# A change to a kernel

A Trainium2 kernel in raw Bass. Each change is traced through the code before it is run; then its result is given, and at the end why.

## The inputs

From the reference program:

~~~python
D_MODEL = 1024
BATCH = 1
SEQ = 256
DEPTH = 2
CTX_LEN = 256
GRID_W = 64
N_EVEN = (DEPTH + 1) // 2
N_ODD = DEPTH // 2
DEEPNORM_ALPHA = (2.0 * DEPTH) ** 0.25
DEEPNORM_BETA = (8.0 * DEPTH) ** -0.25
LN_EPS = 1e-5
RMS_EPS = 1e-6
N_MOD = 9
D_FF = 2816
MACARON_WEIGHT = 0.5
GDN_HEADS = 4
GDN_HEAD_DIM = 128
GDN_WIDTH = GDN_HEADS * GDN_HEAD_DIM
GDN_CONV = 5
GDN_CHUNK = 64
CONV_CH = D_MODEL // 2
CONV_WIDTH = 31
EVEN_SPLITS = (3 * GDN_WIDTH, 4 * GDN_WIDTH, 4 * GDN_WIDTH + 4 * GDN_HEADS)
EVEN_IN = 4 * GDN_WIDTH + 4 * GDN_HEADS + 2 * CONV_CH
EVEN_OUT = GDN_WIDTH + CONV_CH
ATT_HEADS = 8
ATT_KV_HEADS = 2
ATT_GROUP = ATT_HEADS // ATT_KV_HEADS
ATT_HEAD_DIM = 128
ATT_BLOCK = 128
ROPE_THETA = 10000.0
ODD_IN = (ATT_HEADS + 2 * ATT_KV_HEADS) * ATT_HEAD_DIM
ODD_OUT = ATT_HEADS * ATT_HEAD_DIM
HEAD_DIM = 64
A_HEADS = 8
B_HEADS = 8
M_HEADS = 4
M_HEAD_DIM = 128
BRANCH_WIDTH = 512
N_BRANCH = 3
MOBA_BLOCK = 256
MOBA_TOPK = 3
IDX_HEADS = 8
IDX_DIM = 64
def setup_inputs(seed=0):
    out = dict(first_inputs(seed))
    for name, value in second_inputs(seed + 1).items():
        if name != "x":
            out[name + "_2"] = value
    return out
def setup_inputs(seed=0):
    import zlib
    import numpy as np
    out = dict(_drawn_inputs(seed))
    spreads = {}
    factors = {'ctx': 4.92,
     'ada_b': 4.662,
     'gdn_a_log': 4.968,
     'gdn_dt_bias': 3.319,
     'gdn_out_norm': 8.0,
     'cf_dw_bias': 8.0,
     'cf_ln_g': 8.0,
     'cf_ln_b': 8.0,
     'attn_q_norm': 8.0,
     'attn_k_norm': 8.0,
     'norm_g_2': 4.277,
     'mem_norm_g_2': 8.0,
     'final_g_2': 2.722}
    for name, (base, spread) in spreads.items():
        noise = np.random.default_rng([zlib.crc32(name.encode()), seed]).standard_normal(out[name].shape)
        drawn = base * np.exp(spread * noise) if base else spread * noise
        out[name] = __import__('jax').numpy.asarray(drawn.astype(out[name].dtype))
    for name, factor in factors.items():
        out[name] = (out[name] * factor).astype(out[name].dtype)
    return out
~~~

## The kernel

This version passes the check below. Parts that the changes do not touch are left out, as marked.

~~~python
from contextlib import ExitStack
import numpy as np
import concourse.bass as bass
from concourse import mybir
F32 = mybir.dt.float32
F32R = mybir.dt.float32r
ALU = mybir.AluOpType
ACTF = mybir.ActivationFunctionType
AXX = mybir.AxisListType.X
MUL, ADD, SUB = ALU.mult, ALU.add, ALU.subtract
D, T, L = 1024, 512, 256
KD = D // 128
# ... lines 13 to 15 left out
CH = 1024
# ... lines 17 to 19 left out
HC = CH // 2
# ... lines 21 to 24 left out
OFF2 = [sum(IN2[:i]) for i in range(len(IN2))]
# ... lines 26 to 63 left out
def constant_list():
# ... lines 65 to 102 left out
    C, S, R = np.ones((128, L)), np.zeros((128, L)), np.zeros((128, 128))
# ... lines 104 to 140 left out
    def sig(self, *key, by=None, also=None, n=1):
        name = by or SEMAPHORE.get(key[0], key[0])
        self.total[name] = self.total.get(name, 0) + n
        for k in (key, also):
            if k:
                self.at[k] = (name, self.total[name])
        return self.sems.get(name), n
# ... lines 148 to 164 left out
        for key in steps:
# ... lines 166 to 168 left out
        self.bufs, self.free, self.i = bufs, [[] for _ in bufs], -1
    def get(self):
        n = len(self.bufs)
        self.i = next(i % n for i in range(self.i + 1, self.i + 1 + n) if self.free[i % n] is not None)
        free, self.free[self.i] = self.free[self.i], None
        return self.bufs[self.i], free, self.i
    def give(self, i, *steps):
        self.free[i] = list(steps)
def halves(n):
    return [(0, 0, 256), (1, 256, 512)] if n == T else [(0, 0, n)]
def build(nc, nch, W, PRM, CST, XT, MT, OUT, stage="all"):
    ctx = ExitStack()
    with ctx:
# ... lines 182 to 185 left out
        X = sb("X", KD * T)
# ... lines 187 to 197 left out
        arow = sb("arow", 1024)
# ... lines 199 to 205 left out
        def P(name, a=0, b=None):
            t, o, w = at[name]
            return t[:, o + a:o + (w if b is None else b)]
        def B(a, n):
            return big[:, a:a + n]
        def R(a, n):
            return bigr[:, a:a + n]
# ... lines 213 to 219 left out
        MX = [X[:, k * T + 256:(k + 1) * T] for k in range(KD)]
# ... lines 221 to 225 left out
        V = [B(8192 + i * 512, 512) for i in range(4)]
# ... lines 227 to 238 left out
        S = [B(18672 + d * 512, 512) for d in range(2)]
# ... lines 240 to 259 left out
        sig, done = signals.sig, signals.done
        tiles, side, ends, kinds, split_halves, split_at = [], [], set(), [], [], {}
# ... lines 262 to 268 stand in the diff
            ga, ba = sm(8), sm(8)
# ... lines 270 to 276 stand in the diff
            def take(recipe, n=128, raw=False):
                if pos["off"] + n > HC or raw != pos["raw"]:
                    pos["h"] += 1
                    pos["off"], pos["raw"] = 0, raw
                    if pos["h"] % 2 == 0 and pos["h"]:
                        yield "load", pos["h"] // 2 + NSLOT - 1
# ... lines 283 to 288 stand in the diff
                pos["off"] += n
                return h, off, n, (h, off) in ends
            def splits_ahead():
                h = pos["h"]
                while pos["s"] < len(split_halves):
                    nxt = split_halves[pos["s"]]
                    before = split_halves[pos["s"] - NSPL] if pos["s"] >= NSPL else -1
# ... lines 296 to 303 stand in the diff
                old, later[:] = list(later), []
# ... lines 305 to 311 left out
            def advance(gen):
                for s in gen:
                    if s is CUT:
                        return
                    yield s
                if gen in gens:
                    gens.remove(gen)
            def pump(n=1):
                for _ in range(n):
                    if gens:
                        yield from advance(gens[0])
# ... lines 323 to 326 left out
            def linear(key, w, src, n):
                bank, free, bi = banks.get()
                for k, (hi, lo, need) in enumerate(src):
                    tile = yield from take(w(k))
                    yield "linear", key, bank, free, k, len(src), tile, (hi, lo), need, n
                    if k % 4 == 1 and trickle:
                        yield trickle.pop(0)
# ... lines 334 to 353 stand in the diff
                both = [banks.get() for _ in range(len(xs))]
                for k in range(KD):
                    tile = yield from take([(name, idx, 128 * k, 128, c0, w, 0)], w)
# ... lines 357 to 363 left out
            def dual(raw, hi, lo, need, eng="pool"):
                u = new()
                yield "dual", u, raw, hi, lo, need, eng
                return "dlo", u
# ... lines 368 to 384 left out
            def root_spread(n, c):
                u, b, bi, col, cfree, ci = c
                r = yield from spread(n, col[:, 8:8 + n // 128], [("inv", u)])
                cols_.give(ci, r[1])
                return r
            class Sums:
# ... lines 391 to 397 left out
                def add(self, ap, need, last=False):
# ... lines 399 to 409 left out
                    if self.both:
# ... lines 411 to 423 stand in the diff
                    yield "colsum", us, bs, [(accS, self.s)], n, sfree
                    yield from fill(1)
                    c = yield from columns(n, [(accQ, self.q)])
                    u, b, bi, col, cfree, ci = c
                    pos["colsum"] = ("colsum", u)
                    yield "moments", u, us, bs, b, col, nb, count, cfree
                    banks.give(si, ("ln_mean", u))
                    banks.give(bi, ("ln_var", u))
                    yield "deviation", u, col[:, 4:4 + nb], eps, ("ln_pos", u)
                    mean = yield from spread(n, col[:, 0:nb], [("ln_mean", u)])
                    yield from fill(1)
                    yield "inverse", u, col[:, 8:8 + nb], col[:, 4:4 + nb]
                    r = yield from root_spread(n, c)
                    yield from fill(4)
                    return mean, r
# ... lines 439 to 500 left out
            def fill_load(l, g, free):
# ... lines 502 to 506 left out
                    pos["a"] += 1
# ... lines 508 to 517 stand in the diff
                l, g, bank, bi = filled
                filled.clear()
                row, rfree, ri = tmps.get()
# ... lines 521 to 610 left out
            def ffn(f, n, xs, ms, ln, nxt, early=(), late=(), free=(), gap=None):
# ... lines 612 to 649 left out
                if late:
# ... lines 651 to 654 left out
                    pos["auto"] = 0, (KD + 1) * len(late) + 2, 4 * KD + 4
                if gap:
# ... lines 657 to 668 stand in the diff
            def gate_chain():
                for part in ("gates_exp", "gates_ratio", "gates_series0", "gates_series1", "gates_series2", "gates_scan", "gates_back", "gates_rest"):
# ... lines 671 to 678 left out
            def conformer_norm(freed):
# ... lines 680 to 1020 left out
            def rope(raw, need, names, out, ofree, release, u=None):
# ... lines 1022 to 1028 left out
                    release(("rope", u))
                later.append(now)
# ... lines 1031 to 1051 stand in the diff
                first, first_q, second = yield from side_by_side(
                    [("attn_in", m) for m in (8, 0, 9)], [tile_of("attn_w_in", (0,), 128 * m) for m in (8, 0, 9)], [(*XM[k], ms.m[k]) for k in range(KD)], (T, L, T), ms.between)
                yield from run_later()
                f0 = [("down", 2, KD - 1), pos["colsum"]]
                Q = [B(8192 + h * 256, 256) for h in range(8)]
                K = [B(10240 + h * 512, 512) for h in range(2)]
                VK = [B(11264 + k * 256, 256) for k in range(4)]
                O = [(R(12288 + h * 256, 256), R(14336 + h * 256, 256)) for h in range(8)]
# ... lines 1060 to 1062 left out
                MN = [(R(23808 + i * 256, 256), R(25856 + i * 256, 256)) for i in range(8)]
                yield "load_memory", sum(ms.read, [])
                def headnorm(m, n, g, dst, r=None):
# ... lines 1066 to 1076 left out
                    def product(c):
                        b2, key, i2 = yield from root_spread(n, c)
                        r, rfree, ri = tmps.get()
                        raw, wfree, wi_ = raws.get()
# ... lines 1081 to 1085 left out
                        rest = []
                        if n > L:
                            yield "head_rest", u2, dst[:, L:n], raw[:, L:n], f0
                            rest = [("hrest", u2)]
# ... lines 1090 to 1092 left out
                sums = Sums(L, both=False, need=f0)
                xs4 = [(i * 128, i * 128 + 128) for i in range(4)]
# ... lines 1095 to 1103 stand in the diff
                banks.give(ri, ("mem_unit", KD - 1))
                def items():
                    for h in range(8):
                        for i in range(2):
                            def sink(o, t, h=h, i=i):
                                hi, lo = (x[:, i * 128:(i + 1) * 128] for x in O[h])
# ... lines 1110 to 1117 left out
                srcm = []
# ... lines 1119 to 1140 left out
                nxt = yield from norm_cols("ln_g11", "ln_b11", 1, 6, 7)
                return (yield from next_norm(L, L, sums, "ln_g11", "ln_b11", nxt))
            def odd_values(xs4, src, VK, need):
                both = [banks.get() for _ in range(4)]
                for k in range(KD):
                    tile = yield from take([("attn_w_in", (0,), 128 * k, 128, 1280, 256, 0)], 256)
                    yield "by_token", ("attn_v",), [b[0][:, 0:256] for b in both], sum((b[1] for b in both), []), k, tile, xs4, src[k]
                yield from flush()
                for i in range(4):
                    yield "evacuate", ("attn_v", i), VK[i], both[i][0][:, 0:256], [("attn_v",)] + need
                    banks.give(both[i][2], ("evac", "attn_v", i))
                return [("evac", "attn_v", i) for i in range(4)]
            def second_block(xs, tsum):
# ... lines 1154 to 1160 stand in the diff
                QA, KA, VA, GA = tiles_at(8192), tiles_at(9216), tiles_at(10240, 2, 512), tiles_at(11264)
                QB, GB, KB, VB = tiles_at(12288), tiles_at(13312), tiles_at(14336), tiles_at(15360, 2, 512)
                MQ, GM = QB, GB
                QI, KI = tiles_at(16384), B(17408, 256)
                MIX = tiles_at(17664, 24)
# ... lines 1166 to 1187 stand in the diff
                        return linear(("proj", l, piece, m), tile_of("w_in_2", (l,), OFF2[piece] + 128 * m), src, L)
                    def roped(key, b, bi, dst, need):
                        raw, free, i = sqs.get()
                        yield "evacuate", key, raw[:, 0:L], b[:, 0:L], [key] + free
                        banks.give(bi, ("evac",) + key)
                        return rope(raw, [("evac",) + key], ("prT", "prC", "prS"), dst, need, lambda t: sqs.give(i, t))
                    def roped_proj(piece, m, dst, need):
                        b, bi = yield from proj(piece, m)
                        return (yield from roped(("proj", l, piece, m), b, bi, dst, need))
# ... lines 1197 to 1201 left out
                    def gated_pair(piece, m, dst, fn, need):
# ... lines 1203 to 1206 left out
                        for i, (b, bi) in enumerate((r0, r1)):
                            yield "gated", l, piece, m + i, dst[m + i], b[:, 0:L], fn, need
# ... lines 1209 to 1227 stand in the diff
                            rows_ = slice(64 * (h % 2), 64 * (h % 2) + 64)
                            yield "index_head", l, h, [QI[h // 2][rows_, i * 128:(i + 1) * 128] for i in range(2)], KI[rows_, :], b, free + [tQI[h // 2], tKI], rl, rfree, IDX
                            banks.give(bi, ("relu", l, h))
# ... lines 1231 to 1237 stand in the diff
                    def branch_heads(Q, tQ, K, tK, V, tV, G, tG, Y, tY, mask, mneed):
                        for h in range(8):
                            rows_ = slice(64 * (h % 2), 64 * (h % 2) + 64)
                            m = h // 2
                            def sink(o, t, h=h, m=m, rows_=rows_):
# ... lines 1243 to 1249 stand in the diff
                            yield {"q": [Q[m][rows_, i * 128:(i + 1) * 128] for i in range(2)], "k": K[m][rows_, :], "need": [tQ[m], tK[m]],
                                   "scale": 0.125, "mask": (mask, mneed), "v": [V[k][:, h * 64:(h + 1) * 64] for k in range(2)], "vneed": tV,
                                   "rows": rows_, "sink": sink}
                    tY = [[], [], []]
                    def qkvg(p0, Q, K, V, G, need):
# ... lines 1255 to 1260 left out
                        tV = yield from by_token(("val", l, p0), "w_in_2", (l,), OFF2[p0 + 2], 512, [(0, 128), (128, 256)], src, V, need)
# ... lines 1262 to 1267 left out
                    tMQ, tGM = [], []
# ... lines 1269 to 1274 left out
                    def memory_heads():
                        for h in range(4):
                            def sink(o, t, h=h):
# ... lines 1278 to 1289 stand in the diff
                    gens.append(mem_)
                    gens.append(index())
                    tQ, tK, tV, tG = yield from qkvg(0, QA, KA, VA, GA, fl)
# ... lines 1293 to 1295 left out
                    tQ, tK, tV, tG = yield from qkvg(4, QB, KB, VB, GB, mem_end)
                    gens.append(attend(branch_heads(QB, tQ, KB, tK, VB, tV, GB, tG, YB, tY[1], SEL, sel), PB, PT))
                    tX = []
                    for m in range(0, 24, 2):
# ... lines 1300 to 1306 stand in the diff
                        acc = acc[:, 0:L]
                        for n, Y in enumerate((YA, YB, YM)):
                            b, bi = yield from linear(("branch", l, m, n), tile_of("w_branch_2", (l, n), 128 * m), [(*Y[k], tY[n]) for k in range(4)], L)
# ... lines 1310 to 1315 left out
                        t_mg.append(x)
# ... lines 1317 to 1322 stand in the diff
                        yield from tsum.add(Xt[k][:, 0:L], [("x2", l, k)], k == KD - 1)
                r, key, ri = yield from tsum.finish(D, "eps6")
# ... lines 1325 to 1384 left out
        def run(steps):
            for name, *args in order():
                if name in steps:
                    steps[name](*args)
# ... lines 1389 to 1429 left out
        def tensor_program(pe, w):
# ... lines 1431 to 1433 left out
            def finish(ins, tile, key):
                h, end = tile[0], tile[3]
                if key:
                    ins.then_inc(*sig(*key, also=("used", h) if end else None))
                elif end:
                    ins.then_inc(*sig("used", h))
# ... lines 1440 to 1443 left out
            def linear(key, bank, free, k, nk, tile, x, need, n):
                if k == 0:
                    w.all(free, done)
                for step, u in need:
                    w.wait_ge(*done("dhi", u))
                hi, lo = weights(tile)
                out = bank[:, 0:n]
                pe.matmul(out, hi, x[0], start=k == 0, stop=False)
                pe.matmul(out, lo, x[0], start=False, stop=False)
                w.all(need, done)
                finish(pe.matmul(out, hi, x[1], start=False, stop=k == nk - 1), tile, key if k == nk - 1 else None)
# ... lines 1455 to 1483 left out
            def fill(l, g, k, bank, free):
                if k == 0:
                    w.all(free, done)
                    w.wait_ge(*done("fill_in", l, g, KD - 1))
                a = 96 + 4 * k
                pe.matmul(bank, c4[:, a:a + 128], B((KD + k) * T, T), start=k == 0, stop=k == KD - 1).then_inc(*sig("fill", l, g, k))
# ... lines 1490 to 1700 left out
            def rope(u, b, free, raw, need, names, t, tfree, out, ofree):
                w.all(free, done)
                w.all(need, done)
                pe.matmul(b[:, 0:L], P(names[0]), raw[:, 0:L], start=True, stop=True).then_inc(*sig("rot", u))
# ... lines 1705 to 1725 left out
        def scalar_program(act, w):
            def tables():
                w.wait_ge(*done("prm"))
                w.wait_ge(*done("cst"))
# ... lines 1730 to 1736 stand in the diff
                act.activation(hi_half(h), raw_half(h), ACTF.Copy).then_inc(*sig("hi", h))
            def dual(u, raw, hi, lo, need, eng):
                w.all(need, done)
                act.activation(hi, raw, ACTF.Copy).then_inc(*sig("dhi", u))
            def evacuate(key, out, b, need):
                w.all(need, done)
                act.activation(out, b, ACTF.Copy).then_inc(*sig("evac", *key))
            def ada_row(l, g, j, row, bank, rfree):
# ... lines 1745 to 1748 left out
                act.activation(row[rows, :], bank[rows, :], ACTF.Copy).then_inc(*sig("ada_row", l, g))
            def fill_row(l, g, row, bank, free):
                w.wait_ge(*done("fill", l, g, KD - 1))
                w.all(free, done)
                act.activation(row[0:2, :], bank[0:2, :], ACTF.Copy).then_inc(*sig("ada_row", l, g))
# ... lines 1754 to 1756 left out
            def root(u, out, b, scale, eps, need):
                w.all(need, done)
                act.activation(out, b, ACTF.Sqrt, scale=scale, bias=P(eps)).then_inc(*sig("sd", u))
            def deviation(u, v, eps, key):
                w.wait_ge(*done(*key))
                act.activation(v, v, ACTF.Sqrt, bias=P(eps)).then_inc(*sig("sd", u))
            def sqrt_table():
                act.activation(scratch, P("eps5"), ACTF.Sqrt)
            def first_scale(k):
                w.wait_ge(*done("first_mod", k))
# ... lines 1767 to 1771 left out
            def ln_mod(u, k, n, m, G, Bc, need):
                if n == T:
                    w.wait_ge(*done("ln_mul", u, k))
                    w.all(need, done)
                    act.activation(m[:, L:T], Xt[k][:, L:T], ACTF.Identity, scale=G[:, k, 1:2], bias=Bc[:, k, 1:2]).then_inc(*sig("ln_m1", u, k))
            def ln_out(u, k, n, g, b):
                if k % 2 == 0:
                    w.wait_ge(*done("ln_mul", u, k))
# ... lines 1780 to 1871 left out
            def head_root(ts, col):
                w.wait_ge(*done("hsq", ts[-1]))
                act.activation(col, col, ACTF.Sqrt, scale=1.0 / 128, bias=P("eps6")).then_inc(*sig("hsd", ts[0]))
# ... lines 1875 to 1891 left out
            def gated(l, piece, m, dst, b, fn, need):
                w.wait_ge(*done("proj", l, piece, m))
                w.all(need, done)
                act.activation(dst, b, fn).then_inc(*sig("gated", l, piece, m))
            def index_head(l, h, q, k, b, need, rl, rfree, IDX):
                w.wait_ge(*done("idx_mm", l, h))
# ... lines 1898 to 1904 stand in the diff
            def tables():
# ... lines 1906 to 1913 left out
            def start():
# ... lines 1915 to 1918 left out
                dve.memset(arow[:, :], 0.0).then_inc(*sig("arow_0"))
# ... lines 1920 to 1924 left out
                w.wait_ge(*done("csr_0"))
# ... lines 1926 to 1932 stand in the diff
            def dual(u, raw, hi, lo, need, eng):
                if eng == "dve":
                    w.wait_ge(*done("dhi", u))
                    dve.tensor_tensor(lo, raw, hi, SUB).then_inc(*sig("dlo", u, by="dlo_dve"))
            def ada_turn(l, gs, row, bank, free):
                w.wait_ge(*done("ada_t", l, gs[0]))
# ... lines 1939 to 1942 left out
            def ada_vec(l, g, k, acc, conds, slot, j, free):
# ... lines 1944 to 1955 left out
            def ada_mod(l, g, conds, bank):
                w.wait_ge(*done("ada_t", l, g))
# ... lines 1958 to 1960 left out
            def acc_dve(u, dst, src, copy, need):
                w.all(need, done)
                ins = dve.tensor_copy(dst, src) if copy else dve.tensor_tensor(dst, dst, src, ADD)
                ins.then_inc(*sig("acc", u, by="acc_dve"))
            def moments(u, us, bs, b, col, nb, count, cfree):
# ... lines 1966 to 1968 left out
                dve.tensor_scalar(m, bs[:, 0:nb], 1.0 / count, None, MUL).then_inc(*sig("ln_mean", u))
# ... lines 1970 to 1973 left out
                dve.scalar_tensor_tensor(v, b[:, 0:nb], 1.0 / count, v, MUL, SUB).then_inc(*sig("ln_var", u))
# ... lines 1975 to 2002 left out
            def glu(f, m, t, bg, bu, free):
                w.wait_ge(*done("silu", f, m))
                w.wait_ge(*done("up", f, m))
                dve.tensor_tensor(t, t, bu, MUL).then_inc(*sig("glu", f, m))
            def first_mod(k, m, G, Bc, need):
# ... lines 2008 to 2011 left out
                ins.then_inc(*sig("first_mod", k))
# ... lines 2013 to 2015 left out
                dve.tensor_tensor(x, x, mean[:, 0:n], SUB).then_inc(*sig("ln_sub", u, k))
# ... lines 2017 to 2020 left out
                dve.tensor_tensor(x, x, r[:, 0:n], MUL).then_inc(*sig("ln_mul", u, k))
# ... lines 2022 to 2218 left out
                    ins = dve.scalar_tensor_tensor(r4[:, :, q], b4[:, :, 1 - q], P("onorm"), z4[:, :, q], MUL, MUL)
                ins.then_inc(*sig("ho", h))
# ... lines 2221 to 2230 stand in the diff
                dve.scalar_tensor_tensor(raw, b, P(g), r, MUL, MUL).then_inc(*sig("hu", u))
            def scores(u, it, b, free, p, pfree, st, sfree):
# ... lines 2233 to 2261 left out
            def rms_scale(l, k, t, r, need):
                w.all(need, done)
                dve.scalar_tensor_tensor(t, Xt[k][:, 0:L], P(f"norm2_{l}", k, k + 1), r, MUL, MUL).then_inc(*sig("rms", l, k))
# ... lines 2265 to 2295 left out
            def gate_out(u, t, o, G, need):
                w.all(need, done)
                dve.tensor_tensor(t, o, G, MUL).then_inc(*sig("gate_out", u))
            def merge(l, m, n, acc, t, b, mix, need):
                w.wait_ge(*done("branch", l, m, n))
# ... lines 2301 to 2312 left out
            def final(k, r, key):
                x = Xt[k][:, 0:L]
# ... lines 2315 to 2321 stand in the diff
                rope, rms_scale, index_weights, index_head, top8, select, gate_out, merge, add_x, final)})
        def gpsimd_program(pool, w):
# ... lines 2324 to 2330 stand in the diff
            def dual(u, raw, hi, lo, need, eng):
                if eng == "pool":
                    w.wait_ge(*done("dhi", u))
                    pool.tensor_tensor(lo, raw, hi, SUB).then_inc(*sig("dlo", u, by="dlo_pool"))
            def acc_pool(u, dst, src, copy, need):
                w.all(need, done)
                ins = pool.tensor_copy(dst, src) if copy else pool.tensor_tensor(dst, dst, src, ADD)
                ins.then_inc(*sig("acc", u, by="acc_pool"))
            def pads(cps, f0):
# ... lines 2340 to 2344 left out
            def decay(h, d, b, taken):
# ... lines 2346 to 2367 left out
            def conformer_norm(m):
                w.wait_ge(*done("evac", "cf_mean"))
                pool.tensor_tensor(CF[m], CF[m], w_mean, SUB).then_inc(*sig("cfm", m))
                w.wait_ge(*done("cfm", m))
                w.wait_ge(*done("evac", "cf_rstd"))
                pool.tensor_tensor(CF[m], CF[m], w_rstd, MUL).then_inc(*sig("cfn", m))
            def head_rest(u, out, raw, need):
                w.wait_ge(*done("hu", u))
                w.all(need, done)
                pool.tensor_copy(out, raw).then_inc(*sig("hrest", u))
            def rope(u, b, free, raw, need, names, t, tfree, out, ofree):
# ... lines 2379 to 2381 left out
                pool.tensor_tensor(out[:, 0:L], raw[:, 0:L], P(names[1]), MUL).then_inc(*sig("rope_c", u))
            def index_start(l, IDX, need):
# ... lines 2384 to 2390 stand in the diff
            engine = Counting()
            program_of(engine, Waits(engine))
# ... lines 2393 to 2423 left out
    for c, off, n, parts in recipes:
# ... lines 2425 to 2444 left out
~~~

## The check

Each version is built for the chip and then run in the instruction-level simulator with its race detector on. The run must end, and the outputs must be finite and agree with the reference within bounds. A version can fail by a data race, a semaphore race, a deadlock, NaN or inf, wrong values, a read of memory that it has not written, or a refusal by the build. The simulator fills memory that was never written with NaN and refuses most reads of bytes that still belong to an earlier tile.

## Change 1, to the kernel above

~~~diff
--- before.py
+++ after.py
@@ -262,7 +262,7 @@
         CUT = ("cut",)
         def order():
             small_at[0] = small_top
-            pos = {"h": -1, "s": 0, "off": HC, "raw": False, "unsplit": False, "pool": False, "auto": None, "a": 0, "n": 0}
+            pos = {"h": -1, "s": 0, "off": HC, "raw": False, "unsplit": False, "pool": False, "auto": None, "defer": False, "a": 0, "n": 0}
             banks, tmps, sqs = Rot(PS), Rot(wk[0:3]), Rot(wk[3:5])
             cols_ = Rot([sm(16) for _ in range(4)])
             stats = Rot([sm(8) for _ in range(4)])
@@ -270,7 +270,7 @@
             arows = Rot([arow[:, 0:512], arow[:, 512:1024]])
             accs = Rot([(wk[7], wk[8]), (arow[:, 0:512], arow[:, 512:1024])])
             accs.give(1, ("ada_t", 0, 0), ("ada_t", 0, 1))
-            gens, later, trickle, filler, filled = [], [], [], [], []
+            gens, later, trickle, filler, filled, fillers, lower = [], [], [], [], [], [], []
             def new():
                 pos["n"] += 1
                 return pos["n"]
@@ -283,6 +283,8 @@
                     if not signals.at:
                         kinds.append(raw)
                     yield from splits_ahead()
+                    if pos["h"] in [x[0] for x in lower]:
+                        yield from lower_parts()
                 h, off = pos["h"], pos["off"]
                 if not signals.at:
                     tiles.append((h, off, n, recipe))
@@ -296,8 +298,14 @@
                     held = [r for r in range(max(h, 2 * NFIRST), min(2 * (nxt // 2 - NSLOT + 1), len(kinds))) if kinds[r]]
                     if before >= h or held:
                         return
-                    yield "split", nxt, pos["pool"]
+                    yield "split_hi", nxt
                     pos["s"] += 1
+                    lower.append((nxt, pos["pool"]))
+                    if not pos["defer"]:
+                        yield from lower_parts()
+            def lower_parts():
+                while lower:
+                    yield "split_lo", *lower.pop(0)
             def tile_of(name, idx, c0):
                 return lambda k: [(name, idx, 128 * k, 128, c0, 128, 0)]
             def run_later():
@@ -334,20 +342,23 @@
                     if k % 4 == 3 and pos["auto"]:
                         i, steps, of = pos["auto"]
                         pos["auto"] = i + 1, steps, of
-                        if (i + 1) * steps // of > i * steps // of:
-                            yield from pump()
+                        yield from pump((i + 1) * steps // of - i * steps // of)
                 yield from run_later()
                 return bank, bi
             def side_by_side(keys, ws, src, n, between=None, all_=None):
                 all_ = all_ or [banks.get() for _ in keys]
                 ns = n if isinstance(n, tuple) else (n,) * len(keys)
+                pos["defer"] = between is not None
                 for k in range(len(src)):
                     if between:
                         yield from between(k)
+                        yield from lower_parts()
                     hi, lo, need = src[k]
                     for (bank, free, bi), key, w, n in zip(all_, keys, ws, ns):
                         tile = yield from take(w(k))
                         yield "linear", key, bank, free, k, len(src), tile, (hi[:, 0:n], lo[:, 0:n]), need, n
+                pos["defer"] = False
+                yield from lower_parts()
                 yield from run_later()
                 return [(bank, bi) for bank, _, bi in all_]
             def by_token(key, name, idx, c0, w, xs, src, out, need, between=None):
@@ -411,13 +422,17 @@
                         self.s = yield from self.acc(eng, accS, ap, first, need + self.s)
                     self.q = yield from self.acc(eng, accQ, sq, first, [("sq", u)] + self.q)
                     sqs.give(i, *self.q)
-                def finish(self, count, eps):
+                def finish(self, count, eps, fills=(0, 0, 0)):
                     n, nb = self.n, self.n // 128
                     if not self.both:
+                        yield from fill(fills[0])
                         c = yield from columns(n, [(accQ, self.q), (accS, self.p)])
                         pos["colsum"] = ("colsum", c[0])
                         yield from root(n, c, 1.0 / count, eps)
-                        return (yield from root_spread(n, c))
+                        yield from fill(fills[1])
+                        r = yield from root_spread(n, c)
+                        yield from fill(fills[2])
+                        return r
                     bs, sfree, si = banks.get()
                     us = new()
                     yield from fill(2)
@@ -508,10 +523,17 @@
                 for k in range(KD):
                     filler.append(("fill", l, g, k, bank, bfree))
                 filled[:] = [l, g, bank, bi]
+            def rest():
+                while fillers:
+                    for s in fillers.pop(0):
+                        if s is not CUT:
+                            yield s
             def fill(n):
                 for _ in range(n):
                     if filler:
                         yield filler.pop(0)
+                    elif fillers:
+                        yield from advance(fillers[0])
             def fill_end():
                 if not filled:
                     return
@@ -657,12 +679,16 @@
                     yield from fill_load(*gap, [("up", f, KF - 1)])
                 gate = yield from gate_cols(l, 2 + 6 * j, 0.5)
                 sums = Sums(n, need=[pos["colsum"]] if "colsum" in pos else [])
+                srcm = []
                 for k in range(KD):
+                    if f == 3 and k < 4:
+                        srcm.extend((yield from scaled_memory(1, MN1, [("mem_v", 0)], (2 * k, 2 * k + 1))))
                     b, bi = yield from linear(("down", f, k), tile_of("ffn_w_down", (l, j), 128 * k), [(H[m][0], H[m][1], [hs[m]]) for m in range(KF)], n)
                     yield from residual(("down", f, k), b, bi, k, n, gate, sums, xs[k])
                 pos["auto"] = None
                 yield from drain()
                 if not nxt:
+                    fillers.append(keys_between(1, srcm, [("ada_t", 1, 17)]))
                     return (yield from layer_norm(n, sums, *ln))
                 nxt = yield from norm_cols(*nxt)
                 return (yield from next_norm(n, T if f < 2 else L, sums, *ln, nxt))
@@ -1031,21 +1057,34 @@
                 return "rope", u
             def tiles_at(a, n=4, w=256):
                 return [B(a + i * w, w) for i in range(n)]
-            KM, VM = tiles_at(21760), tiles_at(22784, 2, 512)
+            KM, VM = [tiles_at(21760), [arow[:, i * 256:(i + 1) * 256] for i in range(4)]], tiles_at(22784, 2, 512)
+            MN1 = [(R(23808 + i * 256, 256), R(25856 + i * 256, 256)) for i in range(KD)]
             mem_ready = [("mem_unit", k) for k in range(KD)]
             def scaled_memory(l, MN, need, ks=range(KD)):
                 srcm = []
                 for k in ks:
                     t_, free, i = sqs.get()
-                    yield "mem_scale", l, k, t_[:, 0:L], free
-                    t = yield from dual(t_[:, 0:L], *MN[k], [("mem_scale", l, k)] + need)
+                    u = new()
+                    yield "mem_scale", u, l, k, t_[:, 0:L], free
+                    t = yield from dual(t_[:, 0:L], *MN[k], [("mem_scale", u)] + need)
                     sqs.give(i, t)
                     srcm.append((*MN[k], [t]))
                 return srcm
             def memory_keys(l, m, srcm, need):
                 b, bi = yield from linear(("mem_k", l, m), tile_of("w_mem_kv_2", (l,), 128 * m), srcm, L)
-                yield "evacuate", ("km", l, m), KM[m], b[:, 0:L], [("mem_k", l, m)] + need
+                yield "evacuate", ("km", l, m), KM[l][m], b[:, 0:L], [("mem_k", l, m)] + need
                 banks.give(bi, ("evac", "km", l, m))
+            def keys_between(l, srcm, need):
+                for m in range(4):
+                    bank, free, bi = banks.get()
+                    for k, (hi, lo, xneed) in enumerate(srcm):
+                        tile = yield from take(tile_of("w_mem_kv_2", (l,), 128 * m)(k))
+                        yield "linear", ("mem_k", l, m), bank, free, k, KD, tile, (hi, lo), xneed, L
+                        if k % 2 and k < KD - 1:
+                            yield CUT
+                    yield "evacuate", ("km", l, m), KM[l][m], bank[:, 0:L], [("mem_k", l, m)] + need
+                    banks.give(bi, ("evac", "km", l, m))
+                    yield CUT
             def memory_values(l, srcm, need, between=None):
                 return (yield from by_token(("mem_v", l), "w_mem_kv_2", (l,), 512, 512, [(0, 128), (128, 256)], srcm, VM, need, between))
             def odd_mixer(xs, ms):
@@ -1095,9 +1134,9 @@
                 srcv = [(*XM[k], ms.m[k]) for k in range(KD)]
                 yield from run_later()
                 yield from headnorm(9, T, "kn", K[1], second)
-                tV = yield from odd_values(xs4, srcv, VK, f0)
                 for k in range(KD):
                     yield from sums.add(MX[k], [("m",)], k == KD - 1)
+                tV = yield from odd_values(xs4, srcv, VK, f0)
                 r, key, ri = yield from sums.finish(D, "eps6")
                 for k in range(KD):
                     yield "mem_unit", k, r[:, 0:L], key
@@ -1154,7 +1193,7 @@
                 pos["pool"] = True
                 def duals(a, n):
                     return [(R(a + i * 256, 256), R(a + (n + i) * 256, 256)) for i in range(n)]
-                HH, MN, MG = duals(0, 8), duals(4096, 8), duals(4096, 8)
+                HH, MG = duals(0, 8), duals(4096, 8)
                 PT = Rot(tiles_at(4096, 2, 512))
                 WKI, IDX, SEL = (B(5120 + 512 * i, 512) for i in range(3))
                 PB = Rot(tiles_at(6656, 3, 512))
@@ -1166,22 +1205,29 @@
                 YA, YB, YM = (duals(23808 + 2048 * i, 4) for i in range(3))
                 for l in range(2):
                     fl = [("w_out", 0, KD - 1)] if l else [("down", 3, KD - 1), pos["colsum"]]
-                    f_mn = [("mem_v", 1)] if l else fl
+                    f_mn = [("mem_v", 1)] if l else [("mem_k", 1, 3)]
                     if l:
-                        srcm = yield from scaled_memory(l, MN, fl)
-                        for m in range(4):
-                            yield from memory_keys(l, m, srcm, fl)
-                    r, key, ri = yield from tsum.finish(D, "eps6")
-                    src = []
-                    for k in range(KD):
-                        t_, free, i = tmps.get()
-                        yield "rms_scale", l, k, t_[:, 0:L], r[:, 0:L], [key] + free
-                        t = yield from dual(t_[:, 0:L], *HH[k], [("rms", l, k)] + fl)
-                        tmps.give(i, t)
-                        src.append((*HH[k], [t]))
-                    banks.give(ri, ("rms", l, KD - 1))
-                    if l:
-                        yield from memory_values(l, srcm, fl)
+                        fillers.append(memory_values(l, srcm, fl, lambda: iter((CUT,))))
+                    r, key, ri = yield from tsum.finish(D, "eps6", (2, 2, 4) if l else (6, 2, 4))
+                    yield from rest()
+                    src = [(*HH[k], []) for k in range(KD)]
+                    def rms_tile(k):
+                        if k < KD:
+                            t_, free, i = tmps.get()
+                            yield "rms_scale", l, k, t_[:, 0:L], r[:, 0:L], [key] + free
+                            t = yield from dual(t_[:, 0:L], *HH[k], [("rms", l, k)] + fl)
+                            tmps.give(i, t)
+                            src[k][2].append(t)
+                            if k == KD - 1:
+                                banks.give(ri, ("rms", l, KD - 1))
+                    def rms_between(k):
+                        if k == 0:
+                            yield from rms_tile(0)
+                        yield from rms_tile(k + 1)
+                    keys = [("proj", l, 9, 0)] + [("proj", l, 8, m) for m in range(3)]
+                    ws = [lambda k: [("w_in_2", (l,), 128 * k, 128, OFF2[9], 64, 0), ("w_in_2", (l,), 128 * k, 128, OFF2[9], 64, 64)]]
+                    ws += [tile_of("w_in_2", (l,), OFF2[8] + 128 * m) for m in range(3)]
+                    (b, bi), *first_q = yield from side_by_side(keys, ws, src, L, rms_between)
                     tKM = [("evac", "km", l, m) for m in range(4)]
                     tVM = [("evac", "mem_v", l, i) for i in range(2)]
                     def proj(piece, m):
@@ -1209,19 +1255,20 @@
                             banks.give(bi, ("gated", l, piece, m + i))
                             res.append(("gated", l, piece, m + i))
                         return res
-                    b, bi = yield from linear(("proj", l, 9, 0), lambda k: [("w_in_2", (l,), 128 * k, 128, OFF2[9], 64, 0), ("w_in_2", (l,), 128 * k, 128, OFF2[9], 64, 64)], src, L)
-                    tKI = yield from roped(("proj", l, 9, 0), b, bi, KI, fl)
+                    tKI = yield from roped(keys[0], b, bi, KI, fl)
+                    tQI = [(yield from roped(keys[1], *first_q[0], QI[0], fl))]
+                    last_q = yield from proj(8, 3)
+                    tQI.append((yield from roped(keys[2], *first_q[1], QI[1], fl)))
+                    tQI.append((yield from roped(keys[3], *first_q[2], QI[2], fl)))
                     tile = yield from take([("w_in_2", (l,), 128 * k, 128, OFF2[10], 8, 8 * k) for k in range(KD)], 64)
                     yield from flush()
                     b, free, bi = banks.get()
                     yield "index_weights", l, b, free, tile, src, fl
                     banks.give(bi, ("wi", l))
-                    tQI = []
-                    for m in range(4):
-                        tQI.append((yield from roped_proj(8, m, QI[m], fl)))
+                    tQI.append((yield from roped(("proj", l, 8, 3), *last_q, QI[3], fl)))
                     sel = [("sel", l)]
                     def index():
-                        yield "index_start", l, IDX, f_mn
+                        yield "index_start", l, IDX, fl
                         for h in range(8):
                             b, free, bi = banks.get()
                             rl, rfree, ri = tmps.get()
@@ -1231,7 +1278,7 @@
                             tmps.give(ri, ("idx", l, h))
                             yield CUT
                         for r_ in range(8):
-                            yield "top8", l, r_, *((IDX, WKI) if r_ % 2 == 0 else (WKI, IDX)), f_mn
+                            yield "top8", l, r_, *((IDX, WKI) if r_ % 2 == 0 else (WKI, IDX)), fl
                             yield CUT
                         yield "select", l, IDX, SEL
                         yield CUT
@@ -1243,7 +1290,7 @@
                                 w, free, i = tmps.get()
                                 u = new()
                                 yield "gate_out", u, w[rows_, 0:L], o, G[m][rows_, :], [t, tG[m]] + free
-                                x = yield from dual(w[rows_, 0:L], Y[m][0][rows_, :], Y[m][1][rows_, :], [("gate_out", u)] + fl, "dve")
+                                x = yield from dual(w[rows_, 0:L], Y[m][0][rows_, :], Y[m][1][rows_, :], [("gate_out", u)] + fl + f_mn, "dve")
                                 tmps.give(i, x)
                                 tY.append(x)
                                 return "gate_out", u
@@ -1278,12 +1325,12 @@
                                 w, free, i = tmps.get()
                                 u = new()
                                 yield "gate_out", u, w[:, 0:L], o, GM[h], [t, tGM[h]] + free
-                                x = yield from dual(w[:, 0:L], *YM[h], [("gate_out", u)] + fl)
+                                x = yield from dual(w[:, 0:L], *YM[h], [("gate_out", u)] + fl + f_mn)
                                 tmps.give(i, x)
                                 tY[2].append(x)
                                 mem_end[:] = [("gate_out", u)]
                                 return "gate_out", u
-                            yield {"q": [MQ[h][:, i * 128:(i + 1) * 128] for i in range(2)], "k": KM[h], "need": [tMQ[h], tKM[h]],
+                            yield {"q": [MQ[h][:, i * 128:(i + 1) * 128] for i in range(2)], "k": KM[l][h], "need": [tMQ[h], tKM[h]],
                                    "scale": 128.0 ** -0.5, "mask": None, "v": [VM[k][:, h * 128:(h + 1) * 128] for k in range(2)], "vneed": tVM,
                                    "rows": slice(0, 128), "sink": sink}
                     mem_ = attend(memory_heads(), PB, PT)
@@ -1300,7 +1347,7 @@
                         tX.extend((yield from gated_pair(13, m, MIX, ACTF.Sigmoid, fl)))
                         yield from pump()
                     yield from drain()
-                    t_mg = []
+                    t_mg, srcm = [], []
                     fmg = [tY[0][-1], tY[1][-1], tY[2][-1]]
                     for m in range(KD):
                         acc, afree, ai = sqs.get()
@@ -1317,6 +1364,8 @@
                     tsum = Sums(L, both=False, need=[pos["colsum"]])
                     yield "sqrt_table",
                     for k in range(KD):
+                        if l == 0 and k < 4:
+                            srcm.extend((yield from scaled_memory(1, MN1, [("branch", 0, KD - 1, 2)], (2 * k, 2 * k + 1))))
                         b, bi = yield from linear(("w_out", l, k), tile_of("w_out_2", (l,), 128 * k), [(*MG[m], [t_mg[m]]) for m in range(KD)], L)
                         yield "add_x", l, k, b[:, 0:L]
                         banks.give(bi, ("x2", l, k))
@@ -1730,7 +1779,7 @@
             def start():
                 w.wait_ge(*done("prm"))
                 act.activation(cs, P("cond"), ACTF.Silu).then_inc(*sig("cond_s"))
-            def split(h, pool):
+            def split_hi(h):
                 w.wait_ge(*done(*arrived(h)))
                 if split_at[h] >= NSPL:
                     w.wait_ge(*done("used", split_halves[split_at[h] - NSPL]))
@@ -1898,7 +1947,7 @@
                 w.all(rfree, done)
                 act.activation(rl, b, ACTF.Relu).then_inc(*sig("relu", l, h))
             run({f.__name__: f for f in (
-                tables, start, split, dual, evacuate, ada_row, fill_row, square, root, deviation, sqrt_table, first_scale, glu, ln_mod, ln_out, ln_update,
+                tables, start, split_hi, dual, evacuate, ada_row, fill_row, square, root, deviation, sqrt_table, first_scale, glu, ln_mod, ln_out, ln_update,
                 gates_in, gates_exp, gates_ratio, short_conv, conv_silu, conv_glu, z_silu, tail_columns, turn_kv, decay, unit_turn, q_decay,
                 u_values, w_keys, tail_keys, scan_out, head_squares, conformer_silu, head_root, head_unit, scores, probs_turn, gated, index_head)})
         def vector_program(dve, w):
@@ -1926,7 +1975,7 @@
                 link(dve.tensor_copy(c3[:, :, 0:2], cs3))
                 linked()
                 dve.tensor_tensor(c3[:, :, 2:4], cs3, c3[:, :, 0:2], SUB).then_inc(*sig("cond"))
-            def split(h, pool):
+            def split_lo(h, pool):
                 if not (pool and split_at[h] % 2):
                     w.wait_ge(*done("hi", h))
                     dve.tensor_tensor(lo_half(h), raw_half(h), hi_half(h), SUB).then_inc(*sig("lo", h, by="lo_dve"))
@@ -2221,10 +2270,10 @@
             def mem_unit(k, r, key):
                 w.wait_ge(*done(*key))
                 dve.tensor_tensor(MX[k], MX[k], r, MUL).then_inc(*sig("mem_unit", k))
-            def mem_scale(l, k, t, free):
+            def mem_scale(u, l, k, t, free):
                 w.wait_ge(*done("mem_unit", k))
                 w.all(free, done)
-                dve.tensor_scalar(t, MX[k], P(f"mnorm2_{l}", k, k + 1), None, MUL).then_inc(*sig("mem_scale", l, k))
+                dve.tensor_scalar(t, MX[k], P(f"mnorm2_{l}", k, k + 1), None, MUL).then_inc(*sig("mem_scale", u))
             def head_unit(u, n, r, b2, need, raw, b, g, wfree):
                 w.wait_ge(*done("hu_r", u))
                 w.all(wfree, done)
@@ -2315,7 +2364,7 @@
                 w.wait_ge(*done(*key))
                 dve.scalar_tensor_tensor(x, x, P("fin_g", k, k + 1), r, MUL, MUL).then_inc(*sig("final", k))
             run({f.__name__: f for f in (
-                tables, start, split, dual, ada_turn, ada_vec, ada_mod, acc_dve, moments, inverse, norm_cols, gate_cols, residual, glu, first_mod, ln_sub, ln_mul,
+                tables, start, split_lo, dual, ada_turn, ada_vec, ada_mod, acc_dve, moments, inverse, norm_cols, gate_cols, residual, glu, first_mod, ln_sub, ln_mul,
                 ln_mod, alpha_cols, ln_out, gates_in, gates_exp, gates_ratio, gates_series0, gates_series1, gates_series2, gates_scan, gates_back,
                 gates_rest, short_conv, qk_unit, conv_glu, conformer, conformer_moments, gate_columns, tail_columns, decay, decayed, unit,
                 level_p, level_u, scale_u, scan_v, scan_s, scan_out, scan_own, head_root, head_scale, head_out, mem_unit, mem_scale, head_unit, scores,
@@ -2324,7 +2373,7 @@
             def tables():
                 w.wait_ge(*done("prm"))
                 w.wait_ge(*done("cst"))
-            def split(h, use):
+            def split_lo(h, use):
                 if use and split_at[h] % 2:
                     w.wait_ge(*done("hi", h))
                     pool.tensor_tensor(lo_half(h), raw_half(h), hi_half(h), SUB).then_inc(*sig("lo", h, by="lo_pool"))
@@ -2384,7 +2433,7 @@
                 w.all(need, done)
                 w.wait_ge(*done("cst"))
                 pool.tensor_copy(IDX, P("causal")).then_inc(*sig("idx_start", l))
-            run({f.__name__: f for f in (tables, split, dual, acc_pool, pads, decay, decayed, unit, q_decay, conformer_norm,
+            run({f.__name__: f for f in (tables, split_lo, dual, acc_pool, pads, decay, decayed, unit, q_decay, conformer_norm,
                                          head_rest, rope, index_start)})
         programs = (sync_program, tensor_program, scalar_program, vector_program, gpsimd_program)
         for program_of in programs:
~~~

### Trace

1. Hunks in order, without judgement.
- `pos` gains `"defer"`. New lists `fillers` and `lower`.
- `take` issues `lower_parts()` when the new half is listed in `lower`. `split` becomes `split_hi` (ACT) and `split_lo` (DVE or Pool).
- `linear` pumps a count. `side_by_side` sets `defer`.
- `finish` takes `fills`; `fill` can advance `fillers[0]`; `rest` drains it.
- `ffn` with f == 3 scales memory into MN1 and appends `keys_between(1, ...)`.
- `KM` becomes two sets, the second in `arow`. `mem_scale` is keyed by `u`.
- `odd_mixer` adds MX to the sums before `odd_values`.
- `second_block` puts layer 1 values in fillers, rms tiles inside a four-bank `side_by_side`, reorders QI work, and changes `f_mn` and the IDX/top8 needs. Layer 0 `w_out` rescales memory.

2. Split halves. Can PE need `lo` of half h while the DVE entry sits behind something waiting on that PE work? `take` runs `splits_ahead()`, then `if pos["h"] in [x[0] for x in lower]: yield from lower_parts()`, before returning a tile of h. So `split_lo` always precedes the first matmul of h in the common order. Slot reuse: `split_hi` waits `used` of the old half, and `split_lo` waits `done("hi", h)`, which carries that order on. Engine choice is `pool and split_at[h] % 2` in one program and its negation in the other, with the pool flag captured at append, so exactly one engine increments.

3. `side_by_side` with `rms_between`. k=0: tiles 0 and 1 are made, then `src[0]` is read. k=3: tile 4 is made. k=7: `rms_tile(8)` does nothing. `src[k][2].append(t)` precedes the read of `src[k]`, so `linear` sees the `dlo` need and waits `dhi` too. `ri` is returned at tile 7, after which its reader `("rms", l, 7)` guards the bank. Banks: four plus `ri`, five of eight at most. `tmps` has three slots, each given straight after its dual.

4. Does the new `KM[1]` clash inside `arow`? Four tiles of 256 fill columns 0 to 1024 exactly. Other users are `arows` and `accs` slot 1. Does `Sums` draw on `accs`? The printed `finish` uses bare names `accQ` and `accS` with no unpacking, and `add` does likewise, so those are fixed buffers guarded by `pos["colsum"]`. `accs` fits `ada_vec(l, g, k, acc, ...)`, whose data is consumed by `ada_t`. Layer 1 has 9*1024/512 = 18 groups, so g=17 is the last. The evacuation carries `[("ada_t", 1, 17)]`. Matmuls complete in program order per the Trainium skill's TensorE page, so that count covers earlier turns, if 17 is issued last. The gate of f=3 is modulation 8, groups 16 and 17, so the wait is also met before the fillers. Other arow use is in left-out lines.

5. MN1: 23808 to 27904 (hi at 23808, lo at 25856). First write in f=3 waits `("mem_v", 0)`, the last printed reader of that region, if layer 0's keys precede its values; those lines are left out, as is the placement of H. 22 dual tiles of 256 take 11264 columns. KM[0] and VM at 21760 to 23808 already had to survive ffn 3.
Then YA (23808) and YB (25856) overlap MN1 in layer 0. Their dual now has `fl + f_mn` with `f_mn = [("mem_k", 1, 3)]`, the last reader. Second write waits `("branch", 0, KD - 1, 2)`, the last reader of Y. Layer 1's Y writes wait `("mem_v", 1)`. All four hazards have a wait.

6. IDX and WKI at 5120 to 6656 in layer 1 formerly shared with MN at 4096. MN has left; MG remains, last read by `("w_out", 0, 7)`, which is `fl`. Thus dropping `f_mn` there is sound. VM in layer 1: MIX ends at 17664+6144=23808, overlapping VM; its readers finish before merged tiles, hence before `w_out`, hence `fl` orders the values' evacuation.

7. Generators. `keys_between`: four tiles, cuts after k=1, 3, 5 and at the end, so 16 advances. The layer norm of f=3 spends up to 2+1+1+4=8; `tsum.finish` gives 6+2+4=12, and `rest()` pops whatever remains. Advancing an exhausted generator yields nothing, and `if gen in gens` protects the removal. The generator stays referenced in `fillers`, so the early `return` does not close it. Layer 1: `memory_values` takes 8 advances, matching 2+2+4. Its `between` is called in left-out lines of `by_token`; whether with no argument is not visible. `srcm` is bound as an argument, so the later rebind does no harm.

8. Accumulation groups held open across cuts sit in their own banks, so another group's start flag clears nothing in them. The extra held bank during `finish` brings the total to about four or five.

9. `sqs` has two slots. `roped(keys[0])` and `roped(keys[1])`: only one is taken before `proj(8, 3)`, whose `run_later` releases it. Then `keys[2]` and `keys[3]` take both slots. Next comes `roped(("proj", l, 8, 3))`, wanting a third. Between them stands `yield from flush()`. Its body is left out; if it runs the pending `later` entries the two slots return, and its name and its place before evacuations in `odd_values` fit that. Correction to the first sentence: `keys[1]` is roped after `last_q`, so the sequence is keys[0]; run; keys[1], keys[2], keys[3].

10. That makes three ropes with no printed `run_later` among them: `tQI = [(yield from roped(keys[1]...))]` stands before `last_q = yield from proj(8, 3)`, and keys[2], keys[3] after. Re-reading in diff order: keys[0], keys[1], proj, keys[2], keys[3], flush, (8,3). Step 9's first count was the right one apart from two slots being held before `proj`, both released by its `run_later`. No moment needs a third slot provided `flush` empties `later`.

11. MX sums moved before `odd_values`: `sums.add` takes and gives a `sqs` slot while `headnorm(9, ...)` may still be pending. One held slot leaves another; what headnorm holds is left out. Data need `("m",)` is the DMA of MX, passed explicitly. K[1]'s product is merely later than the adds.

12. `mem_scale` key: writer `sig("mem_scale", u)`, waiter `[("mem_scale", u)]`, one engine, unique u. That also separates layer 1's two scalings. `scaled_memory` in f=3 takes and gives `sqs` before the down projection. KM in `arow` is an ordinary SBUF operand for the ACT write and the PE read.

13. Weighing: no printed line fails. The riskiest new access is KM[1] in `arow`, closed by `[("ada_t", 1, 17)]` in `keys_between`; next is Y over MN1, closed by `f_mn`. Residual risks are a race over left-out `arow` or H placement, or a build stop for a missing slot. The forecast is that the kernel passes.

Verdict before the run: it passes the check (chance of passing: 75 in 100).

### Result

The version passed the check. It also gave the right result on a Trainium2 chip.

## Why change 1 passed

A near version deadlocked:

~~~text
DeadlockException: Deadlock detected!
simulate(): machine quiescent with 40 timeline(s) still parked — deadlock:
  core 0 I-13205: parked on SemWait { wait: SyncWait { sync_type: semaphore, id: 180, ant_name: Some("lo_dve"), wait_mode: sem_ge_imm, wait_value: Some(626), wait_reg: None }, receive_overhead_ns: 29 }
  core 0 I-1462: parked on SemWait { wait: SyncWait { sync_type: semaphore, id: 180, ant_name: Some("lo_dve"), wait_mode: sem_ge_imm, wait_value: Some(626), wait_reg: None }, receive_overhead_ns: 0 }
[cut]
~~~

From that version to this one:

~~~diff
--- before.py
+++ after.py
@@ -1065,6 +1065,7 @@
                 for k in ks:
                     t_, free, i = sqs.get()
-                    yield "mem_scale", l, k, t_[:, 0:L], free
-                    t = yield from dual(t_[:, 0:L], *MN[k], [("mem_scale", l, k)] + need)
+                    u = new()
+                    yield "mem_scale", u, l, k, t_[:, 0:L], free
+                    t = yield from dual(t_[:, 0:L], *MN[k], [("mem_scale", u)] + need)
                     sqs.give(i, t)
                     srcm.append((*MN[k], [t]))
@@ -2270,8 +2271,8 @@
                 w.wait_ge(*done(*key))
                 dve.tensor_tensor(MX[k], MX[k], r, MUL).then_inc(*sig("mem_unit", k))
-            def mem_scale(l, k, t, free):
+            def mem_scale(u, l, k, t, free):
                 w.wait_ge(*done("mem_unit", k))
                 w.all(free, done)
-                dve.tensor_scalar(t, MX[k], P(f"mnorm2_{l}", k, k + 1), None, MUL).then_inc(*sig("mem_scale", l, k))
+                dve.tensor_scalar(t, MX[k], P(f"mnorm2_{l}", k, k + 1), None, MUL).then_inc(*sig("mem_scale", u))
             def head_unit(u, n, r, b2, need, raw, b, g, wfree):
                 w.wait_ge(*done("hu_r", u))
~~~

Layer 1's memory is now scaled twice: in `ffn` under `if f == 3 and k < 4`, and again in the layer 0 `w_out` loop. Both call `scaled_memory(1, MN1, ...)`. `sig` stores `self.at[k] = (name, self.total[name])`, so a key signalled twice keeps only its later count.

In the near version both scalings signalled `("mem_scale", 1, k)`. The first `dual` of each k would then wait for a count eight increments too high, reached only by the second scaling. ACT executes `w.all(need, done)` in `dual` before writing `hi`, so it stops there in f=3. The second scaling lies behind work that needs ACT. The cycle closes.

The message shows waits parked on `lo_dve` at 626 (I-13205 and I-1462). These are likely downstream: DVE's `split_lo` waits for ACT's `hi` before raising `lo_dve`, and DVE's `dual`, which waits for ACT's `dhi`, raises `dlo_dve` instead. The message does not name `mem_scale`; the differing lines do.

This version takes `u = new()` per tile, and both `sig("mem_scale", u)` and `[("mem_scale", u)]` use it, so each wait gets its own count. The deciding rule, one count per key, comes from the code's `sig`. The `done` lookup itself is left out.

The trace in hindsight. The forecast was right. Step 12 decided it: "That also separates layer 1's two scalings". It did not say that a shared key would deadlock, and step 13 named `arow` as the riskiest place instead.

Step 6, "IDX and WKI at 5120 to 6656": they end at 6144; SEL fills 6144 to 6656. Step 9, "only one is taken before `proj(8, 3)`": two are, `keys[0]` and `keys[1]`. Step 9, "`keys[1]` is roped after `last_q`": before it; step 10 restores this. Step 10, "three ropes with no printed `run_later` among them": `proj` runs it through `linear`, after two.

Steps 5, 7, 9, 10 and 11 lean on left-out lines; step 4's fixed `accQ` and step 8's bank count were guesses. The pass settles, for this run, the slots, banks and `arow` doubts.

To carry over. When a change makes a step run a second time in a kernel that finds wait values by key, check that every key it signals is still signalled once, since a repeated key makes the earlier wait use the later count.
